# A change to a kernel

A Trainium2 kernel in raw Bass. Each change is traced through the code before it is run; then its result is given, and at the end why.

## The inputs

From the reference program:

~~~python
D_MODEL = 1024
BATCH = 1
SEQ = 512
DEPTH = 1
MIX_WIDTH = D_MODEL
GMLP_WIDTH = MIX_WIDTH // 2
RWKV_WIDTH = MIX_WIDTH - GMLP_WIDTH
HEAD_DIM = 64
GMLP_HEADS = GMLP_WIDTH // HEAD_DIM
RWKV_HEADS = RWKV_WIDTH // HEAD_DIM
CHUNK = 128
DECAY_LORA = 32
ICLR_LORA = 32
GATE_LORA = 96
RWKV_PROJ = 3 * RWKV_WIDTH + DECAY_LORA + ICLR_LORA + GATE_LORA
IN_WIDTH = 2 * GMLP_WIDTH + RWKV_PROJ
N_GROUPS = 4
EXPERTS_PER_GROUP = 8
N_EXPERTS = N_GROUPS * EXPERTS_PER_GROUP
TOP_K = 2
EXPERT_HIDDEN = 512
MOE_BLOCK = 128
RMS_EPS = 1e-6
LN_EPS = 1e-5
GN_EPS = 64e-5
DEPTH_2 = 2
PLE_DIM = 256
N_EVEN = (DEPTH_2 + 1) // 2
N_ODD = DEPTH_2 // 2
SSD_HEADS = 16
SSD_HEAD_DIM = 64
SSD_INNER = SSD_HEADS * SSD_HEAD_DIM
SSD_GROUPS = 2
SSD_HPG = SSD_HEADS // SSD_GROUPS
SSD_STATE = 128
SSD_CONV = 4
SSD_CHUNK = 128
SSD_XBC = SSD_INNER + 2 * SSD_GROUPS * SSD_STATE
SC_DIM = 1024
SC_CONV = 3
MIX_IN = SSD_INNER + SSD_XBC + SSD_HEADS + 3 * SC_DIM
MIX_OUT = SSD_INNER + SC_DIM
def setup_inputs(seed=0):
    out = dict(first_inputs(seed))
    for name, value in second_inputs(seed + 1).items():
        if name != "x":
            out[name + "_2"] = value
    return out
def setup_inputs(seed=0):
    import zlib
    import numpy as np
    out = dict(_drawn_inputs(seed))
    spreads = {}
    factors = {'ada_b': 4.974,
     'norm1_g': 3.462,
     'gmlp_ln_w': 7.621,
     'gmlp_ln_b': 29.05,
     'gmlp_bs': 3.46,
     'rwkv_w2': 6.962,
     'rwkv_a0': 2.727,
     'rwkv_k_k': 26.138,
     'rwkv_k_a': 5.449,
     'rwkv_gn_w': 27.071,
     'rwkv_gn_b': 46.335,
     'norm2_g': 3.524,
     'router_group_b': 8.0,
     'router_expert_b': 22.628,
     'ssd_conv_b_2': 8.0,
     'ssd_d_2': 4.399,
     'ssd_norm_w_2': 29.595,
     'b_qkv_2': 8.0,
     'attn_sinks_2': 8.0,
     'b_o_2': 5.052,
     'b_ple_gate_2': 8.0}
    for name, (base, spread) in spreads.items():
        noise = np.random.default_rng([zlib.crc32(name.encode()), seed]).standard_normal(out[name].shape)
        drawn = base * np.exp(spread * noise) if base else spread * noise
        out[name] = jnp.asarray(drawn.astype(out[name].dtype))
    for name, factor in factors.items():
        out[name] = (out[name] * factor).astype(out[name].dtype)
    return out
~~~

## The kernel

This version passes the check below. Parts that the changes do not touch are left out, as marked.

~~~python
from contextlib import ExitStack
import numpy as np
import concourse.bass as bass
from concourse import mybir
ALU = mybir.AluOpType
ACT = mybir.ActivationFunctionType
AX = mybir.AxisListType
F32 = mybir.dt.float32
I32 = mybir.dt.int32
F32R = mybir.dt.float32r
P = 128
SEQ = 512
# ... lines 13 to 15 left out
HD = 64
# ... lines 17 to 19 left out
UNIT = 2048
N_EXP = 32
# ... lines 22 to 24 left out
PAIRS = N_EXP // 2
LOW_ROWS = 64
# ... lines 27 to 30 left out
MAX_OVER = 2 * SEQ // (LOW_ROWS + 1)
OVER_STEPS = -(-(SEQ - LOW_ROWS) // P)
SBUF_AT = 16512
# ... lines 34 to 41 left out
QUARTER = UNIT // 4
PLAIN_GU = 2
S_AT = 2 * UNIT
FAST_AT = 3 * UNIT
A_AT = ((4 * UNIT, 8 * UNIT - 6 * QUARTER), (FAST_AT, 8 * UNIT - 6 * QUARTER))
# ... lines 47 to 49 left out
Q_CHANNELS = np.array([h * HD + d for h in Q_HEADS for d in range(HD)])
def chan(v):
    v = np.asarray(v).reshape(-1)
    n = -(-v.size // P)
    out = np.zeros((n * P,), v.dtype)
    out[: v.size] = v
    return out.reshape(n, P).T
def every(v):
    v = np.asarray(v).reshape(-1)
    return np.broadcast_to(v, (P, v.size))
def rows(w, k0, nk, cols):
    w = np.asarray(w)[k0 * P:(k0 + nk) * P][:, cols]
    return w.reshape(nk, P, -1).transpose(1, 0, 2)
def quarters(first, second, columns):
    return np.stack([rows(w, k0, 4, columns) for w, k0 in ((second, 0), (second, 4), (first, 0), (first, 4))], 1)
# ... lines 65 to 74 left out
] + [
    ("conv_w", 48, lambda a: np.concatenate([chan(a["ssd_conv_w_2"][0][t]) for t in range(4)], 1)),
    ("conv_b", 12, lambda a: chan(a["ssd_conv_b_2"][0])),
    ("sc_w", 24, lambda a: np.concatenate([chan(a["sc_conv_w_2"][0][t]) for t in range(3)], 1)),
    ("d_skip", 8, lambda a: chan(np.repeat(np.asarray(a["ssd_d_2"][0]), HD))),
# ... lines 80 to 83 left out
    ("b_q", 8, lambda a: chan(np.asarray(a["b_qkv_2"][0])[Q_CHANNELS])),
    ("b_k", 2, lambda a: chan(a["b_qkv_2"][0][1024:1280])),
    ("b_o", 8, lambda a: chan(a["b_o_2"][0])), ("b_ple", 16, lambda a: chan(a["b_ple_gate_2"])),
    ("router_w", 288, lambda a: np.concatenate(
        [rows(a["router_group_w"][0], 0, 8, slice(None)), rows(a["router_expert_w"][0], 0, 8, slice(None))], 2)),
    ("router_b", 36, lambda a: every(np.concatenate([a["router_group_b"][0], a["router_expert_b"][0]]))),
    ("b_v", 256, lambda a: every(a["b_qkv_2"][0][1280:1536])),
    ("sinks", 16, lambda a: every(np.asarray(a["attn_sinks_2"][0])[Q_HEADS])),
# ... lines 92 to 99 left out
def gm1(a):
    ws = np.asarray(a["gmlp_ws"][0]).transpose(2, 0, 1).reshape(P, 1024)
    return np.concatenate([ws, every(a["gmlp_ln_w"][0]), every(a["gmlp_ln_b"][0])], 1)
def gm2(a):
    out = np.zeros((P, 4, 512), np.float32)
    bs = np.asarray(a["gmlp_bs"][0])
# ... lines 106 to 108 left out
    out[0:32, 1] = np.asarray(a["rwkv_w2"][0])
    out[32:64, 1] = np.asarray(a["rwkv_a2"][0])
    out[:, 2] = every(a["rwkv_gn_w"][0])
    out[0:96, 3] = np.asarray(a["rwkv_g2"][0])
    return out.reshape(P, UNIT)
def moe_units(a):
# ... lines 115 to 122 stand in the diff
        plan.append((group, nk, nc, fill))
    def mat(group, key, layer, columns, k0=0, nk=KT):
        n = len(range(*columns.indices(1 << 20))) if isinstance(columns, slice) else len(columns)
        unit(group, nk, n, lambda a: rows(a[key][layer], k0, nk, columns))
# ... lines 127 to 144 left out
    for j in range(8):
        mat(("sc_ch", j), "w_in_mix_2", 0,
            np.r_[3600 + P * j:3728 + P * j, 4624 + P * j:4752 + P * j])
# ... lines 148 to 156 left out
    def ffn(layer):
        for half in range(2):
            for j in GATE_TILES[half]:
                if j < PLAIN_GU:
                    unit(("gu", layer, j), KT, 256, lambda a, j=j: np.concatenate(
                        [rows(a["w_ffn_gate_2"][layer], 0, 8, cols(P * j, P * j + P)),
                         rows(a["w_ffn_up_2"][layer], 0, 8, cols(P * j, P * j + P))], 2))
                else:
                    unit(("gu", layer, j), KT, 256, lambda a, j=j: quarters(
                        a["w_ffn_gate_2"][layer], a["w_ffn_up_2"][layer], cols(P * j, P * j + P)))
            for j in range(4):
                for k0, nk in HALF_UNITS[half]:
                    mat(("down", layer, half, j), "w_ffn_down_2", layer, cols(256 * j, 256 * j + 256), k0, nk)
# ... lines 170 to 177 left out
    for j in range(4):
        unit(("wo", j), KT, 256, lambda a, j=j: rows(
            np.asarray(a["w_o_2"][0])[Q_CHANNELS], 0, 8, cols(256 * j, 256 * j + 256)))
    ffn(1)
    return plan, n_first
PLAN, N_FIRST = dense_plan()
SPLIT_UNITS = [i for i, p in enumerate(PLAN) if p[0][0] not in ("ada",)]
SPLIT_NO = {i: n for n, i in enumerate(SPLIT_UNITS)}
UNITS_OF = {}
# ... lines 187 to 189 left out
FAST_NO = {u: i for i, u in enumerate(FAST)}
# ... lines 191 to 194 left out
def raw_plan():
    slot, use, before = ([None] * len(PLAN) for _ in range(3))
    last, uses = [None] * RAW, [0] * RAW
    for i, u in enumerate(LOAD_ORDER):
# ... lines 199 to 201 left out
        else:
            first_down = g[0] == "down" and g[2:] == (1, 0)
            ways = 2 if g[0] == "gu" or (g[0] == "down" and g[2] == 0) or first_down else\
                3 if g[0] in ("down", "ple_w") else 4
# ... lines 206 to 225 left out
LAST = PAIRS - 1
# ... lines 227 to 268 left out
        for which in ("mix", "ffn"):
# ... lines 270 to 302 left out
def build(nc, x_t, params, w_dense, p_t, w_moe, out_t, stop=None):
    ctx = ExitStack()
    with ctx:
        at_byte = [SBUF_AT]
# ... lines 307 to 319 left out
        gain = sb("gain", 64)
# ... lines 321 to 325 left out
        ident, ones, blk = (masks[:, P * i:P * i + P] for i in range(3))
# ... lines 327 to 333 left out
        def flat(lo, n):
            return arena[:, lo:lo + n]
        def area(lo, tiles):
            return arena[:, lo:lo + tiles * SEQ].rearrange("p (k t) -> p k t", k=tiles)
        X, H, SQA, YC = area(0, 8), area(4096, 8), area(8192, 8), area(22528, 8)
# ... lines 339 to 355 left out
        small = flat(sp + 4864, 512)
# ... lines 357 to 380 left out
        def parts_of(u, nk, nco):
            if u in FAST_NO:
                return fast_parts(A_AT[PLAN[u][0][1]][SPLIT_NO[u] % 2], 3 * QUARTER)
            if PLAN[u][0][0] == "down":
                return [v[:, 0:nk * nco].rearrange("p (k n) -> p k n", k=nk)
                        for v in fast_parts(A_AT[PLAN[u][0][1]][SPLIT_NO[u] % 2], 3 * QUARTER)]
            lo = 2 * (SPLIT_NO[u] % 2) * UNIT
            return [ring_r[:, lo + UNIT * i:lo + UNIT * i + nk * nco].rearrange("p (k n) -> p k n", k=nk)
                    for i in range(2)]
        def area_r(lo, tiles):
            if (lo, tiles) not in rounded:
                rounded[lo, tiles] = nc.alloc_sbuf_tensor_at(f"rounded{lo}_{tiles}", [P, tiles * SEQ], F32R,
                                                             offset=arena_at + 4 * lo)
# ... lines 394 to 396 left out
        class Ahead:
            def __init__(self, cut):
                self.cut, self.n, self.limit = cut, 0, N_FIRST - 1
# ... lines 400 to 407 left out
        def part_ready(eng, name, k):
            eng.wait_ge(sem("x_lo"), PART_NO[(name, k)] + 1)
        def part_hi_ready(eng, name, k):
            eng.wait_ge(sem("x_hi"), PART_NO[(name, k)] + 1)
        g1_at, g2_at = ((RAW + 2 * (SPLIT_NO[last_unit(g)] % 2)) * UNIT for g in (("zu", 1), ("zu", 0)))
        G1, G2 = ring[:, g1_at:g1_at + UNIT], ring[:, g2_at:g2_at + UNIT].rearrange("p (k n) -> p k n", k=4)
        LORAS = [(("lora_wa",), 64, 0), (("lora_g",), 96, 2)]
        VTMP = flat(sp, 2048)
        DECAY = -float(np.exp(-0.5))
# ... lines 417 to 421 left out
        MROW0, MROW = flat(sp, 2048), small
        H_P = parts(o + 3 * 2048, o + 5 * 2048, 8)
        CONV_P, GN_P = parts(14336, 4096, 4), parts(6144, 24576, 4)
        XI = flat(24576, 1024)
        XTS = [ring[:, g1_at + UNIT:g1_at + UNIT + 1024], flat(25600, 1024)]
        ABS = [t.rearrange("p (h t) -> p h t", h=8)
               for t in (ring[:, g1_at + UNIT + 1024:g1_at + 2 * UNIT], flat(18432, 1024))]
        AKS = [t.rearrange("p (h a t) -> p h a t", h=8, a=2)
               for t in (ring[:, g2_at + UNIT:g2_at + 2 * UNIT], flat(20480, 2048))]
# ... lines 431 to 453 left out
        FILLED_XT = [(0, 32, 32, 64), (64, 96, 96, P), (0, 64, 64, P)]
        SIDE, OVER = PAIRS, PAIRS + SIDE_SLOTS
        BLOCKS = OVER + MAX_OVER
# ... lines 457 to 463 stand in the diff
        side_i = ints[:, 88:88 + SIDE_SLOTS]
        side_in = ints[:, 92:92 + SIDE_SLOTS]
        order_i = ints[:, 96:96 + PAIRS]
# ... lines 467 to 489 left out
        ROW, BLK, EO = take_small(8), take_small(8), take_small(MAX_OVER + 1)
        DESC = take_small(8)
        EID, PAIR = take_small(32), take_small(8)
# ... lines 493 to 504 left out
        NONE = float(4 * SEQ)
# ... lines 506 to 511 left out
        OVER_LE = msmall[:, over_at:over_at + 32 * MAX_OVER].rearrange("p (b e) -> p b e", e=32)
        XG = [flat(MB + 6656 + 1024 * i, 1024) for i in range(2)]
        HB = [flat(21504 + 512 * i, 512) for i in range(2)]
        YS = [flat(12800, 1024), flat(13824, 512)]
# ... lines 516 to 520 left out
        def block_tile(b):
            n = BUFFER_OF[b]
            r = RING_BUFFER[n] if n < 4 else n
            t = ring[:, 2 * UNIT * r:2 * UNIT * (r + 1)] if n < 4 else flat((24576, 28672, 4096, 8192)[n - 4], 2 * UNIT)
            return t.rearrange("p (e n) -> p e n", e=2)
        def block_in(b):
            return sem(f"m_in{BUFFER_OF[b]}")
        def comb_bank(n):
            return bank(("comb", n)) if n < 4 else psD[:, (n - 4) // 2, (n - 4) % 2, :]
        def comb_at(k, m):
            return comb_bank(2 * m + k // 4)[:, P * (k % 4):P * (k % 4) + P]
        YG = [flat(4096 + 1024 * i, 1024) for i in range(4)] + [flat(28672 + 1024 * i, 1024) for i in range(4)]
# ... lines 533 to 539 stand in the diff
        gate_bank, up_bank, y_banks = psD[:, 0, 0, :], psD[:, 0, 1, :], psD[:, 1, :, :]
        x_banks, h_bank = psA[:, 0:2, :], psA[:, 2, :]
        side_bank, y_side = psA[:, 2, :], psA[:, 3, :]
        XO, SG, HO = flat(16896, 1024), HB[0], flat(22528, 512)
# ... lines 544 to 565 left out
        def fill_target(name):
            what, p = name
            if what[0] == "x":
                return x_tiles(p % 2, what == "xs")
# ... lines 570 to 577 stand in the diff
            for n in range(4):
# ... lines 579 to 585 stand in the diff
                if l == 6:
                    token_rows_on_chip(sp_)
                if l == 7:
                    sp_.wait_ge(sem("rows_out"), 16 * 4)
                    filled_in(sp_, ("x", 0))
                if p > 0 and p not in pair_at:
                    sp_.wait_ge(sem("moe_consts"), 2)
# ... lines 593 to 601 stand in the diff
            n_over = sp_.value_load(over_i[0:1, MAX_OVER:MAX_OVER + 1], min_val=0, max_val=MAX_OVER)
# ... lines 603 to 613 stand in the diff
            sp_.wait_ge(sem("y_stored1"), 16 * SIDE_SLOTS)
            for m in range(4):
                for c in range(2):
                    sp_.dma_start(YG[4 * c + m], pair_rows[P * (4 * c + m):P * (4 * c + m + 1), :])\
                       .then_inc(sem(f"y_in{m}"), 16)
            load_dense(N_FIRST + 1)
            block_done(sp_, ("d", 1, LAST))
        def gather(pool, e, buf):
            return pool.indirect_dma_start(buf, None, token_rows,
                                           bass.IndirectOffsetOnAxis(ap=idx[:, e:e + 1], axis=0),
                                           bounds_check=SEQ - 1, oob_is_err=False)
        def gather_side(pool, p):
            return pool.indirect_dma_start(XG[1][0:64], None, token_rows,
                                           bass.IndirectOffsetOnAxis(ap=side_in[0:64, p:p + 1], axis=0),
                                           bounds_check=SEQ - 1, oob_is_err=False)
        side_rows = pair_rows.rearrange("r (h n) -> (r h) n", h=2)
        def scatter_side(pool, p):
            return pool.indirect_dma_start(side_rows, bass.IndirectOffsetOnAxis(ap=side_i[:, p:p + 1], axis=0),
                                           YS[1], None, bounds_check=4 * SEQ - 1, oob_is_err=False)
        def scatter(pool, e, buf):
            return pool.indirect_dma_start(pair_rows, bass.IndirectOffsetOnAxis(ap=pair_i[:, e:e + 1], axis=0),
# ... lines 635 to 643 left out
        def moe_pool(pool, step):
# ... lines 645 to 647 left out
            step(pool.iota(EID, [[1, 32]], base=0, channel_multiplier=0, allow_small_or_imprecise_dtypes=True))
            step(pool.iota(KEY0, [[-1, PAIRS]], base=PAIRS - 1, channel_multiplier=0,
                           allow_small_or_imprecise_dtypes=True))
            step(pool.memset(KEY0[:, 0:1], -float(4 * SEQ * PAIRS)))
            step(pool.memset(SLOT0, float(SIDE_AT[0])))
# ... lines 653 to 668 left out
            step(pool.tensor_tensor(PAIR_P, bc(SLOT, [P, PAIRS, PAIRS], 1), bc(EID[:, 0:PAIRS], [P, PAIRS, PAIRS], 2),
                                    ALU.subtract))
            step(pool.tensor_scalar(PAIR_P, PAIR_P, 0.0, None, ALU.is_equal))
            step(pool.tensor_tensor(PAIR_P, PAIR_P, bc(EID[:, 0:PAIRS], [P, PAIRS, PAIRS], 1), ALU.mult))
            half = PAIRS // 2
            while half:
                step(pool.tensor_tensor(PAIR_P[:, :, 0:half], PAIR_P[:, :, 0:half], PAIR_P[:, :, half:2 * half], ALU.add))
                half //= 2
# ... lines 677 to 714 left out
            n_over = pool.value_load(over_i[0:1, MAX_OVER:MAX_OVER + 1], min_val=0, max_val=MAX_OVER)
            with pool.If(n_over > 0):
                for b in range(MAX_OVER):
# ... lines 718 to 721 left out
        def moe_act(act, step, root, ahead, x_hi):
            for k in range(KT):
                act.wait_ge(sem("x_mixed"), k + 1)
                act.activation(SQA[:, k, :], X[:, k, :], ACT.Square).then_inc(sem("sq2"), 1)
            root(stat)
# ... lines 727 to 751 left out
            def y_copy(p):
# ... lines 753 to 757 left out
                dst = YL if p == LAST else YS[0]
                act.activation(dst.rearrange("p (h n) -> p h n", h=2), y_banks, ACT.Copy).then_inc(sem("y_copied"), 1)
            take_rows(("x", 0))
            for p in range(PAIRS):
# ... lines 762 to 766 left out
                    take_rows(("x", p + 1))
                if p > 0:
                    take_rows(("h", p - 1))
                    y_copy(p - 1)
# ... lines 771 to 777 stand in the diff
                with act.Fori(0, MAX_OVER) as b:
                    act.wait_ge(sem("o_pe"), b * 4 + 1)
                    act.activation(XO, x_banks, ACT.Copy).then_inc(sem("o_xe"), 1)
                    act.wait_ge(sem("o_pe"), b * 4 + 2)
# ... lines 782 to 790 left out
            ahead(N_FIRST)
            for m in range(1, 4):
                scale_rows(m)
            for m in range(4):
                for k in range(KT):
# ... lines 796 to 811 stand in the diff
            ready(dve, ("ss", 2))
            by_token(("ss", 2), PRE2)
            step(dve.tensor_scalar(stat, stat, 1.0 / D, 1e-6, ALU.mult, ALU.add))
            inv_sqrt(dve.nop(), stat)
# ... lines 816 to 818 left out
            for k in range(KT):
                dve.scalar_tensor_tensor(H[:, k, :], X[:, k, :], gain[:, k:k + 1], bank(sb2),
# ... lines 821 to 826 left out
            take(lgb, dve.tensor_copy(LGT[0:36], bank(lgb)[0:36]))
# ... lines 828 to 830 left out
            take(lgb, dve.tensor_tensor(LG, bank(lgb)[:, 0:144].rearrange("p (m e) -> p m e", m=4),
                                        bc(pc("router_b"), [P, 4, 36], 1), ALU.add))
            def top(values, top_v, diff, weight, onehot, n):
                step(dve.tensor_reduce(top_v, values, AX.X, ALU.max))
# ... lines 835 to 837 left out
                step(dve.tensor_reduce(T4, weight, AX.X, ALU.max))
# ... lines 839 to 843 left out
            step(dve.tensor_reduce(SEL, TMP, AX.X, ALU.add))
# ... lines 845 to 860 left out
            take(rk, dve.tensor_tensor(RK, BASE, inside, ALU.add))
            two = CNT.rearrange("p (q o) -> p q o", o=2)
            step(dve.tensor_tensor(KEY, two[:, :, 0], two[:, :, 1], ALU.max))
            step(dve.scalar_tensor_tensor(KEY, KEY, float(PAIRS), KEY0, ALU.mult, ALU.add))
            step(dve.tensor_tensor(PAIR_2, bc(KEY, [P, PAIRS, PAIRS], 1), bc(KEY, [P, PAIRS, PAIRS], 2), ALU.is_gt))
            step(dve.tensor_reduce(RANK, PAIR_2, AX.X, ALU.add))
            step(dve.tensor_scalar(SLOT, RANK, float(PAIRS - SIDE_AT[0]), -float(PAIRS - 1), ALU.is_ge, ALU.mult))
# ... lines 868 to 871 left out
            def places(column, row):
                for value, chosen in ((column, BLK), (row, ROW)):
                    step(dve.tensor_tensor(TB, OHAB, bc(value.rearrange("p m e -> p (m e)"), [P, 2, P], 1), ALU.mult))
                    step(dve.tensor_reduce(chosen, TB.rearrange("p c (m e) -> p (c m) e", m=4), AX.X, ALU.add))
# ... lines 876 to 882 left out
            step(dve.tensor_scalar(HIGH, RK, float(LOW_ROWS), float(LOW_ROWS), ALU.is_ge, ALU.mult))
# ... lines 884 to 886 left out
            step(dve.tensor_scalar(IN_FIRST, BLK, 0.0, float(P), ALU.is_gt, ALU.mult))
# ... lines 888 to 896 left out
            take(ix, dve.tensor_scalar(idv, bank(ix)[:, 0:PAIRS], NONE, None, ALU.add))
            step(dve.tensor_scalar(idt, idv, float(SEQ), -float(SEQ), ALU.is_ge, ALU.mult))
            dve.tensor_tensor(idx[:, 0:PAIRS], idt, idv, ALU.add).then_inc(sem("routed"), 1)
            dve.tensor_copy(pair_i[:, 0:PAIRS], idv)
            for c in range(2):
                dve.tensor_scalar(LAST_V[:, c:c + 1], idv[:, LAST:LAST + 1], -float(SEQ * c), None, ALU.add)
            step(dve.tensor_copy(RANK_E.rearrange("p (q o) -> p q o", o=2), bc(RANK, [P, PAIRS, 2], 2)))
            step(dve.tensor_scalar(MORE, RANK_E, float(SIDE_SLOTS), float(SIDE_ROWS), ALU.is_lt, ALU.mult))
            step(dve.scalar_tensor_tensor(LEFT, CNT, -float(LOW_ROWS), MORE, ALU.add, ALU.subtract))
            step(dve.tensor_scalar(OVB, LEFT, 0.0, None, ALU.is_gt))
            for n in range(1, OVER_STEPS):
                step(dve.scalar_tensor_tensor(OVB, LEFT, float(n * P), OVB, ALU.is_gt, ALU.add))
# ... lines 909 to 911 left out
            step(dve.tensor_scalar(BAS, BAS, float(OVER - 1 - SIDE), None, ALU.add))
            step(dve.tensor_scalar(HIGH, RK, float(LOW_ROWS), None, ALU.is_ge))
            step(dve.scalar_tensor_tensor(BASE, HIGH, -float(LOW_ROWS), bc(ROW0, [P, 4, 32], 1), ALU.mult, ALU.add))
            step(dve.tensor_scalar(MORE, MORE, float(LOW_ROWS), None, ALU.add))
            step(dve.tensor_tensor(OHS, RK, bc(MORE, [P, 4, 32], 1), ALU.subtract))
            step(dve.tensor_scalar(QQ, OHS, 0.0, None, ALU.is_ge))
            for n in range(1, OVER_STEPS):
                step(dve.scalar_tensor_tensor(QQ, OHS, float(n * P), QQ, ALU.is_ge, ALU.add))
            step(dve.tensor_tensor(TA, QQ, bc(BAS, [P, 4, 32], 1), ALU.add))
            step(dve.scalar_tensor_tensor(TA, QQ, 0.0, TA, ALU.is_gt, ALU.mult))
            step(dve.tensor_scalar(RANK_E, RANK_E, float(SIDE), None, ALU.add))
# ... lines 923 to 926 left out
            step(dve.scalar_tensor_tensor(OHS, QQ, -float(P), OHS, ALU.mult, ALU.add))
            step(dve.tensor_scalar(OHS, OHS, float(P), None, ALU.add))
# ... lines 929 to 933 left out
            step(dve.tensor_reduce(GS, GE, AX.X, ALU.add))
# ... lines 935 to 939 left out
            def late_places():
                dve.wait_ge(sem("late_idx"), 1)
                step(dve.tensor_scalar(LATE_V, side_bank[:, 0:LATE], NONE, None, ALU.add))
                step(dve.tensor_scalar(LATE_T, LATE_V, float(SEQ), -float(SEQ), ALU.is_ge, ALU.mult))
# ... lines 944 to 947 left out
                for q in range(4):
                    at_q = slice(32 * (q - q % 2), 32 * (q - q % 2) + 32)
                    step(dve.tensor_scalar(SIDE_V[32 * q:32 * q + 32], LATE_V[at_q, 0:SIDE_SLOTS], 2.0, float(q % 2),
                                           ALU.mult, ALU.add))
                dve.tensor_copy(side_i, SIDE_V).then_inc(sem("routed"), 1)
            def overflow_blocks():
                step(dve.tensor_tensor(OVER_LE, bc(INC, [P, MAX_OVER, 32], 1), bc(EID[:, 0:MAX_OVER], [P, MAX_OVER, 32], 2),
# ... lines 955 to 960 stand in the diff
                if p in SIDE_AT:
                    dve.wait_ge(sem("gu_done"), side_count(p))
                else:
# ... lines 964 to 981 left out
            def last_weights():
                dve.wait_ge(sem("moe_consts"), 3)
                dve.wait_ge(sem("last_w"), 3)
                for c in range(2):
                    step(dve.scalar_tensor_tensor(DIAG[c], TOKEN, LAST_V[:, c:c + 1], w_rows[c],
# ... lines 987 to 1006 left out
            n_over = dve.value_load(over_i[0:1, MAX_OVER:MAX_OVER + 1], min_val=0, max_val=MAX_OVER)
            with dve.If(n_over > 0):
                with dve.Fori(0, MAX_OVER) as b:
                    dve.wait_ge(sem("o_sg"), b + 1)
                    dve.tensor_tensor(HB[1], SG, up_bank, ALU.mult).then_inc(sem("o_h"), 1)
# ... lines 1012 to 1022 stand in the diff
                   .then_inc(sem("y_summed"), 1)
            sum_rows(0)
            ahead(N_FIRST)
            sum_rows(1)
            for m in range(4):
                if m in (1, 2):
                    sum_rows(m + 1)
                for k in range(KT):
                    dve.wait_ge(sem("combined"), 2 * m + k // 4 + 1)
# ... lines 1032 to 1041 stand in the diff
                if k < KT:
                    dve.scalar_tensor_tensor(X[:, k, :], X[:, k, :], pc("final_g", k), small[:, :],
                                             ALU.mult, ALU.mult).then_inc(sem("x_final"), 1)
                if k >= 1:
                    x_lo("x0", k - 1, X0_P, X[:, k - 1, :])
            ahead(N_FIRST + 1)
# ... lines 1048 to 1050 left out
        def moe_tensor(pe, aux, filled, dense, colsum, product, keep_clock, spread):
            out = aux(("ss", 2))
            for k, src in enumerate([PRE2, SQA[:, 6, :], SQA[:, 7, :]]):
                pe.wait_ge(sem("presum" if k == 0 else "sq2"), 1 if k == 0 else 6 + k)
                mm = pe.matmul(out, ones, src, start=(k == 0), stop=(k == 2))
# ... lines 1056 to 1079 left out
            filled(pe.matmul(out[:, P:2 * P], ones, sums, start=True, stop=True))
# ... lines 1081 to 1096 left out
            def down(tiles):
# ... lines 1098 to 1112 left out
            def fill(name):
                what, p = name
                if what[0] == "x":
                    pe.wait_ge(sem(f"xg_in{int(what == 'xs')}"), 16 * (p if what == "x" else sides_before(p) + 1))
                    src = XG[what == "xs"]
# ... lines 1118 to 1121 left out
                else:
                    pe.wait_ge(sem("h_done"), main_count(p) if what == "h" else side_count(p))
                    src = HB[what == "hs"]
# ... lines 1125 to 1127 left out
                for k in range(KT if what[0] == "x" else 4):
                    rows_ = src[0:P if what in ("x", "h") else 64, P * k:P * k + P]
# ... lines 1130 to 1140 left out
            def gate_up_block(j, p):
                b = ("gu", j, p)
                pe.wait_ge(block_in(b), 16 * BUFFER_USE[b])
# ... lines 1144 to 1172 left out
            def down_block(i, p):
                b = ("d", i, p)
                pe.wait_ge(block_in(b), 16 * BUFFER_USE[b])
# ... lines 1176 to 1242 left out
            with pe.If(n_over > 0):
                pe.wait_ge(sem("y_copied"), PAIRS)
                pe.wait_ge(sem("y_side_copied"), SIDE_SLOTS)
                with pe.Fori(0, MAX_OVER) as b:
# ... lines 1247 to 1250 left out
                    gate_up([over_tile(j) for j in range(4)]).then_inc(sem("o_pe"), 1)
# ... lines 1252 to 1261 left out
            def square_sum(m):
                blk_ = slice(P * m, P * m + P)
# ... lines 1264 to 1429 left out
        def second_act(act, step, root, ahead, x_hi):
# ... lines 1431 to 1443 left out
            act.activation(gain[0:16, 56:57], pc("a_log")[0:16], ACT.Exp).then_inc(sem("dt_exp"), 1)
# ... lines 1445 to 1451 left out
            for q in range(12):
# ... lines 1453 to 1456 left out
                dst = YS2[:, q, :] if q < 8 else BC[:, q - 8, :]
# ... lines 1458 to 1460 left out
                act.activation(dst, dst, ACT.Silu).then_inc(sem("xbc_done"), 1)
# ... lines 1462 to 1522 left out
            def layer_norm(n, root_done=lambda: None, part_done=lambda k: None):
                for k in range(KT):
                    act.wait_ge(sem("ln_c"), KT * n + k + 1)
                    act.activation(SQ2K[:, k, :], X[:, k, :], ACT.Square).then_inc(sem("ln_sq"), 1)
# ... lines 1527 to 1530 left out
                def add_bias(k):
                    part_ready(act, (("gu", "ple")[n % 2], layer), k)
                    act.activation(X[:, k, :], X[:, k, :], ACT.Identity, bias=bias[k]).then_inc(sem("ln_x"), 1)
# ... lines 1534 to 1694 left out
        def second_vector(dve, step, take, inv_sqrt, ahead, x_lo, by_token):
# ... lines 1696 to 1768 left out
            for q in range(12):
                g, b = ("xbc", q // 2), q % 2
                dst = YS2[:, q, :] if q < 8 else BC[:, q - 8, :]
# ... lines 1772 to 1845 left out
            def ys_lo(j):
                part_hi_ready(dve, "ys", j)
                dve.tensor_tensor(YS_LO[:, j, :], YS2[:, j, :], YS_HI[j], ALU.subtract)\
                   .then_inc(sem("x_lo"), 1)
# ... lines 1850 to 1873 left out
            def layer_norm(n):
# ... lines 1875 to 1889 left out
                for k in range(KT + 1):
# ... lines 1891 to 1893 left out
                    if k >= 1:
                        part_hi_ready(dve, (("gu", "ple")[n % 2], layer), k - 1)
                        dve.scalar_tensor_tensor(X_P[1][:, k - 1, :], X[:, k - 1, :],
                                                 pc(f"ln_{which}_b", 8 * layer + k - 1), X_P[0][:, k - 1, :],
                                                 ALU.add, ALU.subtract).then_inc(sem("x_lo"), 1)
# ... lines 1899 to 1920 left out
            for layer in range(2):
# ... lines 1922 to 1929 left out
                def input_sums():
# ... lines 1931 to 1939 left out
                    for i in range(4):
# ... lines 1941 to 1945 left out
                        dve.tensor_tensor(SUM_P[1][:, cs], SUMS[i], SUM_P[0][:, cs], ALU.subtract)\
                           .then_inc(sem("x_lo"), 1)
# ... lines 1948 to 1976 left out
                def hidden_lo(s):
# ... lines 1978 to 1980 left out
                    dve.tensor_tensor(lo_, CB[s % 2][:, 0:2, :], hi, ALU.subtract).then_inc(sem("x_lo"), 1)
# ... lines 1982 to 1988 left out
                def plain_lo(j):
                    part_hi_ready(dve, ("hid", layer), j)
                    dve.tensor_tensor(HID_P[1][:, j, :], TH[j], HID_P[0][:, j, :], ALU.subtract)\
                       .then_inc(sem("x_lo"), 1)
# ... lines 1993 to 2104 left out
        def second_tensor(pe, aux, filled, dense, colsum, weights, product, tile_of, spread_stat, keep_clock):
# ... lines 2106 to 2158 left out
            for j in range(8):
# ... lines 2160 to 2167 left out
                for o_ in range(2):
                    h = 2 * j + o_
                    for c in range(4):
                        cs = slice(P * c, P * c + P)
                        dst = out[HD * o_:HD * o_ + HD, cs]
# ... lines 2173 to 2374 left out
        def _(sp_):
            sp_.dma_start(XF, x_t).then_inc(sem("x_in"), 16)
            sp_.dma_start(par[:, :], params).then_inc(sem("par_in"), 16)
            def load(i):
                _, nk, nco, _ = PLAN[i]
                slot, before = RAW_SLOT[i], RAW_BEFORE[i]
                if before is not None:
# ... lines 2382 to 2390 left out
                    if slot == 3 and done:
                        sp_.wait_ge(sem("units_done"), last_unit(("down", layer_of(done[-1]), 1, 3)) + 1)
# ... lines 2393 to 2395 left out
            for i in LOAD_ORDER[:N_FIRST]:
# ... lines 2397 to 2402 left out
                if i == last_unit(("zu", 1)) + RAW:
                    for n, h in ((1, 0), (0, 1)):
                        at = g1_at if n == 0 else g2_at
                        sp_.wait_ge(sem("units_done"), last_unit(("zu", h)) + 1)
                        sp_.dma_start(ring[:, at:at + UNIT], w_dense[len(PLAN) + n]).then_inc(sem(f"gm{n + 1}_in"), 16)
# ... lines 2408 to 2418 left out
            step = Steps(pool, sem("pool_step"))
# ... lines 2420 to 2487 left out
        def _(act):
            step = Steps(act, sem("act_step"))
            roots = [0]
            def root(ap):
                roots[0] += 1
                act.wait_ge(sem("root_in"), roots[0])
                act.activation(ap, ap, ACT.Sqrt).then_inc(sem("root_out"), 1)
            def cut(n):
# ... lines 2496 to 2500 left out
                src = raw_quarters(FAST_NO[u], 1, 3) if u in FAST_NO else ring_of(u, nk, nco)
                act.activation(parts_of(u, nk, nco)[0], src, ACT.Copy).then_inc(sem("w_hi"), 1)
            ahead = Ahead(cut)
            ahead.limit = last_unit(("zu", 1))
            def x_hi(dst, src, **kw):
                act.activation(dst, src, ACT.Identity if kw else ACT.Copy, **kw).then_inc(sem("x_hi"), 1)
            act.wait_ge(sem("x_in"), 16)
            act.activation(SQAF[:, 0:2048], XF[:, 0:2048], ACT.Square).then_inc(sem("sq1"), 1)
            act.wait_ge(sem("pool_step"), 1)
# ... lines 2510 to 2527 left out
            def halves(name, h, buf, first):
                ahead.enter((name, h))
                group_ready(act, (name, h))
                for b in range(2):
                    n = first + 2 * h + b
                    act.activation(buf[:, 2 * h + b, :], dbank((name, h))[:, b, :], ACT.Identity,
                                   scale=gain[:, 8 + n:9 + n]).then_inc(sem("shift_a"), 1)
                if (name, h) != ("r", 0):
                    ahead.leave((name, h))
            def lora(g, w, i, n):
                ahead.enter(g)
                group_ready(act, g)
                act.activation(LO[0:w, i, :], dbank(g)[0:w, 0, :], ACT.Identity,
                               scale=gain[0:w, 8 + n:9 + n]).then_inc(sem("shift_a"), 1)
# ... lines 2542 to 2565 left out
            act.activation(gain[:, 32:48], gain[:, 48:64], ACT.Exp, scale=DECAY).then_inc(sem("chunk_gain"), 1)
# ... lines 2567 to 2605 left out
            def chain_copy(name, c, dst, src):
                chain_ready(act, name, c)
                act.activation(dst, src, ACT.Copy).then_inc(sem("chain_free"), 1)
# ... lines 2609 to 2663 left out
        def _(dve):
            step = Steps(dve, sem("dve_step"))
            asked = [0]
            def inv_sqrt(ins, ap):
                asked[0] += 1
                ins.then_inc(sem("root_in"), 1)
                dve.wait_ge(sem("root_out"), asked[0])
                step(dve.reciprocal(ap, ap))
            def ask_root():
                asked[0] += 1
                dve.nop().then_inc(sem("root_in"), 1)
                return asked[0]
            def inverse(count, ap):
                dve.wait_ge(sem("root_out"), count)
                step(dve.reciprocal(ap, ap))
            def take(name, ins):
                ins.then_inc(freed(name), 1)
                dve.wait_ge(freed(name), AUX_NO[name] // 4 + 1)
            def by_token(name, scratch):
# ... lines 2683 to 2686 left out
            def cut(n):
# ... lines 2688 to 2691 left out
                src = raw_quarters(FAST_NO[u], 1, 3) if u in FAST_NO else ring_of(u, nk, nco)
                dve.tensor_tensor(lo_, src, hi, ALU.subtract).then_inc(sem("w_lo"), 1)
            ahead = Ahead(cut)
            ahead.limit = last_unit(("zu", 1))
            def x_lo(name, k, both, src):
                part_hi_ready(dve, name, k)
                dve.tensor_tensor(both[1][:, k, :], src, both[0][:, k, :], ALU.subtract).then_inc(sem("x_lo"), 1)
# ... lines 2699 to 2711 left out
            def normed(tiles):
                for k in tiles:
                    ins = dve.tensor_tensor(H[:, k, :], X[:, k, :], small[:, :], ALU.mult)
# ... lines 2715 to 2781 left out
            half = small[:, 64:80]
# ... lines 2783 to 2898 left out
            def both(m):
# ... lines 2900 to 2920 left out
            def level_5(d):
                for q in range(2):
# ... lines 2923 to 2931 left out
                    take(n_, dve.tensor_tensor(XTS[d % 2][:, qs], XTS[d % 2][:, qs], bank(n_), ALU.add))
            def level_6(d):
                for q in range(2):
# ... lines 2935 to 2937 left out
                    take(n_, dve.tensor_tensor(XTS[d % 2][:, qs], XTS[d % 2][:, qs], bank(n_), ALU.add))
                    dve.nop().then_inc(sem("x_new"), 1)
            def new_state(c):
                chain_ready(dve, "st", c)
                fac = gain[:, 32:48].rearrange("p (j c) -> p j c", c=4)[:, :, c:c + 1].to_broadcast([P, 4, P])
# ... lines 2943 to 2952 left out
            def centred(c):
                n_ = ("gnm", c)
                ready(dve, n_)
                take(n_, dve.scalar_tensor_tensor(chunk(V, c), bank(n_).rearrange("p (j t) -> p j t", j=4), -1.0 / HD,
                                                  chunk(V, c), ALU.mult, ALU.add))
                dve.nop().then_inc(sem("gn_c"), 1)
            def variance(c):
# ... lines 2960 to 2962 left out
                take(n_, dve.tensor_scalar(chunk_norm(c), bank(n_)[rows_, 0:P], 1.0 / HD, 64e-5, ALU.mult, ALU.add))
                return ask_root()
            def scales(c, asked_at):
                inverse(asked_at, chunk_norm(c))
                dve.nop().then_inc(sem("norm"), 1)
            def normed(c):
# ... lines 2969 to 2971 left out
                take(n_, dve.tensor_tensor(v, v, bank(n_).rearrange("p (j t) -> p j t", j=4), ALU.mult))
# ... lines 2973 to 2976 left out
                take(g_, dve.tensor_tensor(v, v, bank(g_).rearrange("p (j t) -> p j t", j=4), ALU.mult))
                if c >= 2:
                    dve.nop().then_inc(sem("y_halves"), 1)
            def yc_lo(k, dst, src, hi):
                part_hi_ready(dve, "yc", k)
                dve.tensor_tensor(dst, src, hi, ALU.subtract).then_inc(sem("x_lo"), 1)
# ... lines 2983 to 3002 left out
            ahead.limit = N_FIRST - 1
# ... lines 3004 to 3009 left out
            for h in range(4):
                ahead.enter(("w_out", h))
                group_ready(dve, ("w_out", h))
                for b in range(2):
                    j = 2 * h + b
                    dve.scalar_tensor_tensor(X[:, j, :], dbank(("w_out", h))[:, b, :], mod[:, 16 + j:17 + j],
                                             X[:, j, :], ALU.mult, ALU.add).then_inc(sem("x_mixed"), 1)
                dve.wait_ge(sem("x_mixed"), 2 * h + 2)
                dve.nop().then_inc(group_freed(("w_out", h)), 1)
# ... lines 3019 to 3025 stand in the diff
        @block.tensor
        def _(pe):
            done_aux = [0]
# ... lines 3029 to 3045 left out
            def keep_clock(bank_, n):
                for _ in range(n):
                    pe.matmul(bank_, ones, masks[:, 0:SEQ], start=True, stop=True)
            def dense(group, rhs, widths=(P, P), at=None, order=lambda k: k, part=None, half_done=None):
# ... lines 3050 to 3054 left out
                units = UNITS_OF[group]
                k0, total = 0, sum(nk for _, nk, _ in units)
                for i, (u, nk, nco) in enumerate(units):
# ... lines 3058 to 3079 left out
            def tile_of(both):
                return lambda k: (both[0][:, k, :], both[1][:, k, :])
            def colsum(name, src, tiles, m=ones, ready_at=None):
                out = aux(name)
                for k in range(tiles):
                    if ready_at is not None:
                        pe.wait_ge(sem(ready_at[0]), ready_at[1](k))
                    mm = pe.matmul(out, m, src(k), start=(k == 0), stop=(k == tiles - 1))
# ... lines 3088 to 3095 left out
            def modulation(c, j, unit):
                out = aux(("mr", c, j))
                u, nk, nco = UNITS_OF[("ada", unit)][0]
# ... lines 3099 to 3112 left out
            pe.wait_ge(sem("pool_step"), 1)
# ... lines 3114 to 3288 left out
            def half(lv, d):
# ... lines 3290 to 3352 left out
            def w_out(h, k0, k1):
# ... lines 3354 to 3359 left out
                for b in range(2):
                    for k in range(k0, k1):
                        both = CONV_P if k < 4 else GN_P
# ... lines 3363 to 3451 left out
~~~

## The check

Each version is built for the chip and then run in the instruction-level simulator with its race detector on. The run must end, and the outputs must be finite and agree with the reference within bounds. A version can fail by a data race, a semaphore race, a deadlock, NaN or inf, wrong values, a read of memory that it has not written, or a refusal by the build. The simulator fills memory that was never written with NaN and refuses most reads of bytes that still belong to an earlier tile.

## Change 1, to the kernel above

~~~diff
--- before.py
+++ after.py
@@ -115,8 +115,9 @@
     w = {key: np.asarray(a[f"moe_w_{key}"][0]) for key in ("gate", "up", "down")}
     both = np.concatenate([w[key].reshape(N_EXP, 4, 2, P, HID).transpose(0, 1, 3, 2, 4) for key in ("gate", "up")], 4)
     down = w["down"].reshape(N_EXP, 2, 2, P, D).transpose(0, 1, 3, 2, 4)
-    return np.ascontiguousarray(
-        np.concatenate([both.reshape(N_EXP, 4, P, UNIT), down.reshape(N_EXP, 2, P, UNIT)], 1).astype(np.float32))
+    units = np.concatenate([both.reshape(N_EXP, 4, P, UNIT), down.reshape(N_EXP, 2, P, UNIT)], 1)
+    by_pair = units.reshape(PAIRS, 2, 6, P, UNIT).transpose(0, 2, 3, 1, 4)
+    return np.ascontiguousarray(by_pair.astype(np.float32))
 def dense_plan():
     plan = []
     def unit(group, nk, nc, fill):
@@ -457,7 +458,8 @@
         X0_P = parts(14336, 27648, 8)
         token_rows = nc.dram_tensor("token_rows", (SEQ, D), F32, kind="Internal").ap()
         pair_rows = nc.dram_tensor("pair_rows", (2 * SEQ, D), F32, kind="Internal").ap()
-        ints = nc.alloc_sbuf_tensor_at("ints", [P, 112], I32, offset=at_byte[0])
+        ints = nc.alloc_sbuf_tensor_at("ints", [P, 144], I32, offset=at_byte[0])
+        over_pair, over_half = (ints[:, 112 + 16 * i:112 + 16 * i + MAX_OVER] for i in range(2))
         idx = ints[:, 0:BLOCKS]
         over_i = ints[:, 36:37 + MAX_OVER]
         pair_i = ints[:, 52:52 + BLOCKS]
@@ -533,7 +535,7 @@
         ZERO = YL = flat(17920, 1024)
         TOKEN = LAST_W = flat(20736, SEQ)
         DIAG = [flat(23296 + SEQ * c, SEQ) for c in range(2)]
-        LAST_V = flat(33224, 2)
+        LAST_V, PAIR_E = flat(33224, 2), flat(33368, MAX_OVER)
         SPREAD = flat(33232, P)
         w_rows = [psA[:, 1 + 2 * c, :] for c in range(2)]
         SQ3 = area(MB + 15360, 8)
@@ -570,8 +572,8 @@
             return h_tiles(what == "hs")
         def bc(ap, shape, axis):
             return ap.unsqueeze(axis).to_broadcast(shape)
-        def expert_unit(e, j, tile):
-            return tile, w_moe[e, j].rearrange("e p n -> p (e n)")
+        def expert_unit(q, e, j, tile):
+            return tile, w_moe[q, j, :, e].rearrange("q p e n -> p (q e n)")
         def over_tile(j):
             return flat(24576 + UNIT * (j % 4), UNIT)
         def token_rows_on_chip(eng):
@@ -579,7 +581,6 @@
                 eng.wait_ge(sem(f"aux_free{n}"), (AUX_NO[("ht", 3, 1)] - n) // 4 + 1)
         def moe_sync(sp_, load_dense):
             sp_.wait_ge(sem("units_done"), N_FIRST)
-            pair_weights = w_moe.rearrange("(q e) u p n -> q e u p n", e=2)
             pair_at = {}
             for l, b in enumerate(LOADS):
                 kind, j, p = b
@@ -593,9 +594,10 @@
                     pair_at[p] = sp_.value_load(order_i[0:1, p:p + 1], min_val=0, max_val=PAIRS - 1)
                 if l >= BLOCK_SLOTS:
                     block_done(sp_, BLOCK_ORDER[l - BLOCK_SLOTS])
-                unit = pair_weights[0:1, :, j + 4 * (kind == "d")] if p == 0 else\
-                    pair_weights[bass.ds(pair_at[p], 1), :, j + 4 * (kind == "d")]
-                sp_.dma_start(block_tile(b), unit.rearrange("q e p n -> p (q e) n")).then_inc(block_in(b), 16)
+                unit = w_moe[0:1, j + 4 * (kind == "d")] if p == 0 else\
+                    w_moe[bass.ds(pair_at[p], 1), j + 4 * (kind == "d")]
+                sp_.dma_start(block_tile(b).rearrange("p e n -> p (e n)"), unit.rearrange("q p e n -> p (q e n)"))\
+                   .then_inc(block_in(b), 16)
             block_done(sp_, ("gu", 2, LAST))
             load_dense(N_FIRST)
             sp_.wait_ge(sem("over_ready"), 1)
@@ -603,11 +605,12 @@
             with sp_.If(n_over > 0):
                 sp_.wait_ge(sem("m_used"), len(BLOCK_ORDER))
                 for b in range(MAX_OVER):
-                    ex = sp_.value_load(over_i[0:1, b:b + 1], min_val=0, max_val=N_EXP - 1)
+                    pair_ = sp_.value_load(over_pair[0:1, b:b + 1], min_val=0, max_val=PAIRS - 1)
+                    half = sp_.value_load(over_half[0:1, b:b + 1], min_val=0, max_val=1)
                     for j in range(6):
                         if j == 4:
                             sp_.wait_ge(sem("o_pe"), b * 4 + 2)
-                        dst, src = expert_unit(bass.ds(ex, 1), j, over_tile(j))
+                        dst, src = expert_unit(bass.ds(pair_, 1), bass.ds(half, 1), j, over_tile(j))
                         sp_.dma_start(dst, src).then_inc(sem("o_weights"), 16)
                     sp_.wait_ge(sem("o_stored"), (b + 1) * 16)
             sp_.wait_ge(sem("y_stored0"), 16 * PAIRS)
@@ -771,7 +774,6 @@
                     silu(p)
             take_rows(("h", PAIRS - 1))
             ahead.limit = len(PLAN)
-            act.activation(gain[:, 31:32], ones[:, 0:1], ACT.Sqrt)
             n_over = act.value_load(over_i[0:1, MAX_OVER:MAX_OVER + 1], min_val=0, max_val=MAX_OVER)
             y_copy(LAST)
             with act.If(n_over > 0):
@@ -796,16 +798,15 @@
                     act.wait_ge(sem("x_moe"), KT * m + k + 1)
                     act.activation(SQ3[:, k, P * m:P * m + P], X[:, k, P * m:P * m + P], ACT.Square)\
                        .then_inc(sem("sq3"), 1)
-                if m > 1:
-                    root(small[:, P * (m - 2):P * (m - 1)])
-                if m == 2:
-                    ahead(N_FIRST + 1)
-            for m in (2, 3):
-                root(small[:, P * m:P * m + P])
+                if m > 0:
+                    root(small[:, P * (m - 1):P * m])
+            root(small[:, 3 * P:4 * P])
             for k in range(KT):
                 act.wait_ge(sem("x_final"), k + 1)
                 x_hi(X0_P[0][:, k, :], X[:, k, :])
-        def moe_vector(dve, step, take, inv_sqrt, ahead, x_lo, by_token):
+                if k == 3:
+                    ahead(N_FIRST + 1)
+        def moe_vector(dve, step, take, inv_sqrt, ask_root, inverse, ahead, x_lo, by_token):
             dve.nop().then_inc(sem("moe_start"), 1)
             step(dve.memset(HB[1], 0.0))
             step(dve.scalar_tensor_tensor(gain[:, 0:8], mod[:, 32:40], 1.0, pc("norm2_g"), ALU.add, ALU.mult))
@@ -955,6 +956,13 @@
                                        ALU.is_le))
                 step(dve.tensor_reduce(EO[:, 0:MAX_OVER], OVER_LE, AX.X, ALU.add))
                 step(dve.tensor_scalar(EO[:, 0:MAX_OVER], EO[:, 0:MAX_OVER], float(N_EXP - 1), None, ALU.min))
+                step(dve.tensor_reduce(PAIR_E, OVER_LE.rearrange("p b (q o) -> p b q o", o=2)[:, :, :, 1],
+                                       AX.X, ALU.add))
+                step(dve.tensor_scalar(PAIR_E, PAIR_E, float(PAIRS - 1), None, ALU.min))
+                step(dve.tensor_copy(over_pair, PAIR_E))
+                step(dve.scalar_tensor_tensor(EO[:, 0:MAX_OVER], PAIR_E, -2.0, EO[:, 0:MAX_OVER],
+                                              ALU.mult, ALU.add))
+                step(dve.tensor_copy(over_half, EO[:, 0:MAX_OVER]))
                 step(dve.tensor_copy(EO[:, MAX_OVER:MAX_OVER + 1], INC[:, 31:32]))
                 dve.tensor_copy(over_i[:, 0:MAX_OVER + 1], EO[:, 0:MAX_OVER + 1]).then_inc(sem("over_ready"), 1)
             def hidden_rows(p):
@@ -1012,11 +1020,11 @@
                     dve.wait_ge(sem("o_pe"), b * 4 + 3)
                     dve.tensor_copy(HO, h_bank).then_inc(sem("o_hte"), 1)
                     dve.wait_ge(sem("o_stored"), (b + 1) * 16)
-            def mean_root(m):
+            def mean(m):
                 blk_ = slice(P * m, P * m + P)
                 dve.wait_ge(sem("ss3"), m + 1)
                 step(dve.tensor_scalar(small[:, blk_], comb_bank(m)[:, 0:P], 1.0 / D, 1e-6, ALU.mult, ALU.add))
-                inv_sqrt(dve.nop(), small[:, blk_])
+                return ask_root()
             def sum_rows(m):
                 dve.wait_ge(sem("y_scaled"), m + 1)
                 dve.scalar_tensor_tensor(YG[m], YG[4 + m], W2[:, m, :], YG[m], ALU.mult, ALU.add)\
@@ -1032,10 +1040,13 @@
                     dve.scalar_tensor_tensor(X[:, k, P * m:P * m + P], comb_at(k, m),
                                              mod[:, 40 + k:41 + k], X[:, k, P * m:P * m + P],
                                              ALU.mult, ALU.add).then_inc(sem("x_moe"), 1)
-                if m > 1:
-                    mean_root(m - 2)
-            mean_root(2)
-            mean_root(3)
+                if m in (1, 2):
+                    asked_ = mean(m - 1)
+            inverse(asked_, small[:, 0:2 * P])
+            asked_ = mean(2)
+            mean(3)
+            inverse(asked_, small[:, 2 * P:3 * P])
+            inverse(asked_ + 1, small[:, 3 * P:4 * P])
             for k in range(4):
                 dve.nop().then_inc(freed(("comb", k)), 1)
             for k in range(KT + 1):
@@ -3019,7 +3030,7 @@
             if stop == 1:
                 dve.nop().then_inc(sem("result"), 1)
                 return
-            moe_vector(dve, step, take, inv_sqrt, ahead, x_lo, by_token)
+            moe_vector(dve, step, take, inv_sqrt, ask_root, inverse, ahead, x_lo, by_token)
             if stop == 2:
                 return
             second_vector(dve, step, take, inv_sqrt, ahead, x_lo, by_token)
~~~

### Trace

**Step 1. The hunks in order.**
- `moe_units`: result becomes (pair, unit, P, 2, UNIT) = (16, 6, 128, 2, 2048).
- `ints`: 112 to 144 columns. `over_pair` and `over_half` are new.
- `PAIR_E = flat(33368, MAX_OVER)` is new.
- `expert_unit` takes a pair, a half and j.
- `moe_sync`: `pair_weights` goes; block DMAs read `w_moe[pair, unit]` flattened to 4096 columns.
- Overflow loads use two `value_load`s per block in place of one.
- `moe_act`: the spare `ACT.Sqrt` into `gain[:, 31:32]` goes; the roots move; `ahead(N_FIRST + 1)` moves into the `x_final` loop.
- `moe_vector`: takes `ask_root` and `inverse`.
- `overflow_blocks`: pair and half are computed.
- `mean_root` becomes `mean`, touching `small`, `comb_bank(m)`, `ss3`, `root_in`.
- The m loop and its tail are regrouped; the caller passes the two new functions.

**Step 2. Weight layout.** `units` is (32, 6, P, UNIT). Reshape to (16, 2, 6, P, UNIT), then transpose (0, 2, 3, 1, 4), gives [q, u, p, e, n] = unit u of expert 2q+e. The old view "(q e) u p n" with e=2 named the same element. Gate/up j uses unit j; down uses j+4, so 4 and 5. `w_moe[0:1, j + ...]` is [1, 128, 2, 2048]; "q p e n -> p (q e n)" is [128, 4096], with e step 2048 and n step 1, so it merges. The destination `block_tile(b)` is [128, 2, 2048] over 4096 contiguous columns, flattened the same way. Expert 0 lands in columns 0..2047 and expert 1 in 2048..4095, as before. One DMA still adds 16 to `block_in(b)`.

**Step 3. Overflow source.** `w_moe[q, j, :, e]` with two one-element dynamic slices is [1, 128, 1, 2048], and becomes [128, 2048], equal to `over_tile(j)`. Partitions come from dim 0 on the SBUF side. Each row is 8 KiB contiguous.

**Step 4. Is the pair index right?** MAX_OVER = 1024 // 65 = 15. `OVER_LE[b, e]` is INC[e] <= b, with INC cumulative and therefore nondecreasing. The view `[:, :, :, 1]` is [128, 15, 16], covering the odd experts. If its sum is q, expert 2q-1 satisfies the test and 2q+1 does not, so the full sum is 2q or 2q+1. EO - 2·PAIR_E is thus 0 or 1. Past the last block, EO is 32 clipped to 31 and PAIR_E is 16 clipped to 15, giving half 1. All values lie within the `max_val` limits.

**Step 5. Order of those writes.** EO is clipped before it becomes the half, and each line is wrapped in `step`. `over_pair` and `over_half` are copied inside steps. The `over_i` copy that follows increments `over_ready`, and the sync engine has `wait_ge(sem("over_ready"), 1)` before any load. `over_i[0:15]` now holds halves; its former printed reader used `ex`, which is gone. Column MAX_OVER still gets INC[31], so every `n_over` is unchanged.

**Step 6. Addresses.** `over_pair` is columns 112..126 and `over_half` 128..142, inside 144 and past `order_i` (96..111). Growth is 128 bytes per partition; the total cannot be formed. PAIR_E is 33368..33382; `SPREAD` ends at 33360 and `LAST_V` is 33224..33225. Does PAIR_E meet `small` at sp+4864, or `msmall`? sp and the msmall lines are left out, so no printed line shows an overlap. The printed YG and block tiles at 28672 end at 32768.

**Step 7. Registers.** Sync now makes 30 loads in the overflow branch where it made 15, beside up to 15 pair loads. The Trainium skill does not say how many registers the sequencer has. This stays a build risk without a deciding line.

**Step 8. Root counts.** Let N requests stand before. DVE: m=1 calls `mean(0)` (N+1), m=2 calls `mean(1)` (N+2, kept in `asked_`), then `inverse` waits `root_out` >= N+2 and inverts columns 0..255. Next `mean(2)` is N+3 and is kept, `mean(3)` is N+4, and the inverses wait N+3 and N+4. ACT issues root 0 at m=1, root 1 at m=2, root 2 at m=3, and root 3 after the loop: four, in the same order. Only DVE raises `root_in` and only ACT raises `root_out`, each compared with >=. The request nop is sequencer-only, but the `step` around `tensor_scalar` waits for completion before it.

**Step 9. Can the earlier mean deadlock?** After m=1, DVE waits `ss3` >= 1. That needs `square_sum(0)` on PE, which needs ACT's squares for m=0; ACT makes those before root 0. The order of `square_sum` against the combines on PE is left out. DVE has issued `sum_rows(0)`, `(1)` and `(2)` by then, so PE can get through combines 0, 1 and 2. Only a `square_sum(0)` placed after combine 3 would block, as `sum_rows(3)` comes at m=2. The old pairing of m with m-2 fits a placement no later than after combine 2. At m=2, `sum_rows(3)` precedes `mean(1)`, so all four combines may go ahead of it. No printed line closes the first case completely.

**Step 10. The rest of the cycle.** ACT at m=1 needs `x_moe` up to 16, which DVE issued before `mean(0)`. At m=2 it needs 24, and DVE goes from `mean(0)` to m=2 without waiting on `root_out`. At m=3 it needs 32, issued before `inverse`. Root 2 waits for `mean(2)`, which follows root 1. `mean(3)` needs the squares of m=3, issued before root 2. The chain ends.

**Step 11. Banks and `small`.** `comb_at(k, m)` is bank 2m + k//4, while `mean(m)` reads bank m. Banks 0 and 1 belong to combine 0, and banks 2 and 3 to combine 1. The banks of sums 1 to 3 were drained by `x_moe` before the squares that feed them; bank 0 only before the later squares of m=0. `mean(1)` writes columns 128..255 of `small` while root 0 may be on 0..127: disjoint. Both inverses are stepped before the final loop reads `small`, and the `freed(("comb", k))` nops follow every mean.

**Step 12. The moved `ahead`.** ACT now cuts unit N_FIRST+1 after x_hi for k=3. DVE's final loop needs `x_hi` k-1 for its lo parts. Could ACT's cut wait on DVE there? The unit's load follows `y_in` and `block_done` on sync, and neither depends on `x_final`. DVE's own `ahead(N_FIRST + 1)` is after its loop, so it waits for a cut that ACT will reach. Cutting later only shrinks overlap with earlier users of those ring bytes.

**Step 13. The removed Sqrt.** It carried no wait or increment. It wrote `gain` column 31, outside the printed gain ranges 0..15 and 32..63. A pass of the build places the table load before an activation that needs it, so later roots stay right.

**Step 14. Weighing.** No fault follows from the printed lines. The riskiest new wait is `mean(0)` on `ss3` after m=1; the printed support is `sum_rows(m + 1)` at m=1, which lets PE pass combine 2. The riskiest new access is PAIR_E, past SPREAD's end at 33360; its write and reads are ordered by `step`. Unseen PE order, sequencer registers and arena neighbours leave some doubt. The forecast is a pass.

Verdict before the run: it passes the check (chance of passing: 82 in 100).

### Result

The version passed the check.

## Why change 1 passed

A near version failed with a data race:

~~~text
RaceCondition: Single-core race (core 0)
WRITE(arena_57) without proper synchronization with prior op READ(arena_57) which is Pool instruction #85, but this WRITE is only synchronized with Pool instructions through #82.
Prior Instruction I-2209 :  PL TensorTensor wait:S[pool_step]>=76 out=[dt.float32@arena_57_set+21248:[[33600, 128], [1, 256]]] in=[dt.float32@arena_57_set+21248:[[33600, 128], [1, 256]], dt.float32@arena_57_set+14204:[[33600, 128], [0, 16], [1, 16]]] op=AluOpType.mult  update:S[pool_step]++1
[cut]
~~~

From that version to this one:

~~~diff
--- before.py
+++ after.py
@@ -536,5 +536,5 @@
         TOKEN = LAST_W = flat(20736, SEQ)
         DIAG = [flat(23296 + SEQ * c, SEQ) for c in range(2)]
-        LAST_V = flat(33224, 2)
+        LAST_V, PAIR_E = flat(33224, 2), flat(33368, MAX_OVER)
         SPREAD = flat(33232, P)
         w_rows = [psA[:, 1 + 2 * c, :] for c in range(2)]
@@ -957,9 +957,9 @@
                 step(dve.tensor_reduce(EO[:, 0:MAX_OVER], OVER_LE, AX.X, ALU.add))
                 step(dve.tensor_scalar(EO[:, 0:MAX_OVER], EO[:, 0:MAX_OVER], float(N_EXP - 1), None, ALU.min))
-                step(dve.tensor_reduce(EID[:, 0:MAX_OVER], OVER_LE.rearrange("p b (q o) -> p b q o", o=2)[:, :, :, 1],
+                step(dve.tensor_reduce(PAIR_E, OVER_LE.rearrange("p b (q o) -> p b q o", o=2)[:, :, :, 1],
                                        AX.X, ALU.add))
-                step(dve.tensor_scalar(EID[:, 0:MAX_OVER], EID[:, 0:MAX_OVER], float(PAIRS - 1), None, ALU.min))
-                step(dve.tensor_copy(over_pair, EID[:, 0:MAX_OVER]))
-                step(dve.scalar_tensor_tensor(EO[:, 0:MAX_OVER], EID[:, 0:MAX_OVER], -2.0, EO[:, 0:MAX_OVER],
+                step(dve.tensor_scalar(PAIR_E, PAIR_E, float(PAIRS - 1), None, ALU.min))
+                step(dve.tensor_copy(over_pair, PAIR_E))
+                step(dve.scalar_tensor_tensor(EO[:, 0:MAX_OVER], PAIR_E, -2.0, EO[:, 0:MAX_OVER],
                                               ALU.mult, ALU.add))
                 step(dve.tensor_copy(over_half, EO[:, 0:MAX_OVER]))
~~~

The fragile place is the scratch for the pair numbers. `overflow_blocks` on the Vector engine needs 15 columns, and `PAIR_E = flat(33368, MAX_OVER)` gives it columns 33368 to 33382. These lie past `SPREAD`, which ends before 33360, and inside the arena row of 33600 that the message shows.

The near version put those numbers into `EID[:, 0:MAX_OVER]`. Pool still reads `EID` as the index row in `pool.tensor_tensor(PAIR_P, PAIR_P, bc(EID[:, 0:PAIRS], ...), ALU.mult)`. The message names that read, I-2209, Pool instruction #85. Its second input at 14204, with steps `[0, 16], [1, 16]`, matches the `EID` broadcast. The unsafe write was ordered only after Pool #82. The cut message does not print the writer; it is likely the `tensor_reduce` into `EID`.

The rule comes from the message: an overwrite must be ordered after the other engine's last read. The skill's overview agrees that engines have separate streams and meet only through semaphores. `step` orders the Vector engine's own chain, not Pool's read. With `PAIR_E`, the Vector engine only reads `EID` there, so both engines read and nobody overwrites.

The trace in hindsight. The forecast was right. Step 6 weighed the address of `PAIR_E` and step 14 called it the riskiest new access, but neither asked which engine could still read the scratch; its separation from `EID` is what mattered.

Step 9, "fits a placement no later than after combine 2": the old `mean_root(0)` ran at m=2, after `sum_rows(3)`, so combine 3 could precede it too. Step 11, "Both inverses": three `inverse` calls precede the final loop.

Step 13, "0..15": the printed `gain[:, 8 + n:9 + n]` does not bound n at 7, so that range is unproved.

Steps 6, 7, 9 and 12 rested partly on left-out lines or unstated limits. The pass settles the checker's doubts about arena overlap, register count and the `ss3` order; on a chip, not run.

To carry over. When an added Vector computation needs scratch, list the other engines' reads and writes of the chosen bytes, DMAs included, and find the wait that covers the last of each; a chain of own-engine steps does not cover Pool's reads.
